# Two-layer modulated trunk: gated convolution, RWKV time mixing, squared-ReLU MLPs, final norm

A Trainium2 kernel in Tile, and a series of changes to it. Each change is traced through the code, then its result is given.

The kernel keeps the activations `x` in SBUF as eight 128×512 blocks (parked in DRAM from the start of layer 1 until `g == 1`) and streams weight tiles through the tag "raw", splitting each into a high and a low part so that three TensorE passes form one product in PSUM. Layer 0 is a gated convolution and an MLP; `ada_pump` meanwhile works through 80 units that build all of `mods` but `mods[0, 0]` and `mods[0, 1]`, with the products on VectorE and the sum over partitions on TensorE. Layer 1 starts with a chunked RWKV recurrence: a triangular inverse is formed per 64-step chunk, then `step` carries the state through eight chunks for four groups while generators fill in preparation and output work. The large tiles share `NBIG` = 36 slots of tag "b", the scratch tiles `NTMP` = 8 slots of tag "t". Semaphores follow from the tracked reads and writes of each tile, and a few `held` and `behind` edges fix the order around slot reuse.

## The inputs

The reference program's inputs, by name, type and shape:

~~~text
x: float32 [1, 512, 1024]
c: float32 [1, 1024]
norm_g: float32 [2, 2, 1024]
final_g: float32 [1024]
ada_w: float32 [2, 1024, 6144]
ada_b: float32 [2, 6144]
conv_w_in: float32 [1, 1024, 3072]
conv_w: float32 [1, 3, 1024]
conv_w_out: float32 [1, 1024, 1024]
rw_mu: float32 [1, 6, 1024]
rw_w_rkv: float32 [1, 3, 1024, 1024]
rw_w_o: float32 [1, 1024, 1024]
rw_w0: float32 [1, 1024]
rw_w1: float32 [1, 1024, 64]
rw_w2: float32 [1, 64, 1024]
rw_a0: float32 [1, 1024]
rw_a1: float32 [1, 1024, 64]
rw_a2: float32 [1, 64, 1024]
rw_g1: float32 [1, 1024, 160]
rw_g2: float32 [1, 160, 1024]
rw_k_k: float32 [1, 1024]
rw_k_a: float32 [1, 1024]
rw_r_k: float32 [1, 16, 64]
rw_ln_w: float32 [1, 1024]
rw_ln_b: float32 [1, 1024]
rw_v0: float32 [0, 1024]
rw_v1: float32 [0, 1024, 32]
rw_v2: float32 [0, 32, 1024]
mlp_w1: float32 [2, 1024, 4096]
mlp_w2: float32 [2, 4096, 1024]
~~~

## The kernel

This version passes the check below.

~~~python
import math
from contextlib import ExitStack
import concourse.bass as bass
import concourse.tile as tile
from concourse import mybir
from concourse.masks import make_identity
from concourse._compat import with_exitstack
F32 = mybir.dt.float32
F32R = mybir.dt.float32r
AF = mybir.ActivationFunctionType
ALU = mybir.AluOpType
PSUM = bass.MemoryType.PSUM
DRAM = bass.MemoryType.DRAM
P = 128
D = 1024
T = 512
KB = D // P
NFF = 4
C0 = math.exp(-0.5)
NBIG, NTMP, NRAW, NCV = 36, 8, 2, 3
NORM_EPS = 1e-6
GN_EPS = 64e-5
VEC = {n: i for i, n in enumerate(
    ["c", "ng00", "ng01", "ng10", "ng11", "fg"]
    + [f"ab{l}{v}" for l in range(2) for v in range(6)]
    + ["cw0", "cw1", "cw2"] + [f"mu{i}" for i in range(6)]
    + ["w0", "a0", "kk", "ka", "rk", "lnw", "lnb"])}
NVEC = len(VEC)
@with_exitstack
def trunk(ctx: ExitStack, tc: tile.TileContext, x_in, vec_in, ada0, ada, cin_a, wmain,
          l1_in, g1_in, l2_in, g2_in, out, stop=None):
    nc = tc.nc
    V, A, G, PE = nc.vector, nc.scalar, nc.gpsimd, nc.tensor
    const = ctx.enter_context(tc.tile_pool(name="const", bufs=1))
    ps = ctx.enter_context(tc.tile_pool(name="ps", bufs=8, space=PSUM))
    dram = ctx.enter_context(tc.tile_pool(name="dram", bufs=1, space=DRAM))
    pool = ctx.enter_context(tc.tile_pool(name="pool", bufs=1))
    cnt = [0]
    def uid():
        cnt[0] += 1
        return cnt[0]
    def bank(shape=(P, T)):
        return ps.tile(list(shape), F32, tag="ps", name=f"ps{uid()}")
    def sm(shape, bufs=2):
        return const.tile(list(shape), F32, tag="s" + "_".join(map(str, shape)), name=f"sm{uid()}", bufs=bufs)
    def big(shape=(P, 2, T), dt=F32R):
        return pool.tile(list(shape), dt, tag="b", name=f"b{uid()}", bufs=NBIG)
    def wtile(shape):
        return pool.tile(list(shape), F32R, tag="w", name=f"w{uid()}", bufs=2 * NCV)
    def tmp(dt=F32):
        return pool.tile([P, T], dt, tag="t", name=f"t{uid()}", bufs=NTMP)
    def pair():
        t = big()
        return t[:, 0], t[:, 1]
    def blocks():
        t = [big(dt=F32) for _ in range(KB // 2)]
        return [t[k // 2][:, k % 2] for k in range(KB)]
    x = blocks()
    vec = const.tile([P, NVEC * KB], F32, name="vec")
    for k in range(KB):
        nc.sync.dma_start(x[k], x_in[:, k * T:(k + 1) * T])
    nc.sync.dma_start(vec, vec_in)
    def vv(n, k=None):
        o = VEC[n] * KB
        return vec[:, o:o + KB] if k is None else vec[:, o + k:o + k + 1]
    ident = const.tile([P, P], F32, name="ident")
    make_identity(nc, ident)
    ones = const.tile([P, P], F32, name="ones")
    G.memset(ones, 1.0)
    epsn = const.tile([P, 1], F32, name="epsn")
    G.memset(epsn, NORM_EPS)
    epsg = const.tile([P, 1], F32, name="epsg")
    G.memset(epsg, GN_EPS)
    cact = const.tile([P, KB], F32, name="cact")
    A.activation(cact, vv("c"), AF.Sigmoid)
    V.tensor_tensor(cact, cact, vv("c"), op=ALU.mult)
    wst = dict(raw={}, cv={}, nraw=0, ncv=0, pos=0)
    NW = wmain.shape[0]
    def split(dst_hi, dst_lo, src, eng=None):
        A.copy(dst_hi, src)
        (eng or V).tensor_tensor(dst_lo, src, dst_hi.bitcast(F32), op=ALU.subtract)
    def raw(src, shape=(P, KB, P)):
        t = pool.tile(list(shape), F32, tag="raw", name=f"raw{uid()}", bufs=NRAW)
        nc.sync.dma_start(t, src)
        return t
    def w_raw(upto):
        while wst["nraw"] < min(upto, NW):
            i = wst["nraw"]
            wst["raw"][i] = raw(wmain[i].rearrange("p (k m) -> p k m", m=P))
            wst["nraw"] += 1
    def w_conv(upto):
        while wst["ncv"] < min(upto, NW):
            i = wst["ncv"]
            w_raw(i + 1)
            hi, lo = wtile((P, KB, P)), wtile((P, KB, P))
            split(hi, lo, wst["raw"].pop(i))
            wst["cv"][i] = (hi, lo)
            wst["ncv"] += 1
    def w_take(n):
        i = wst["pos"]
        wst["pos"] += n
        w_conv(i + n)
        return [wst["cv"].pop(i + q) for q in range(n)]
    def w_ahead():
        w_conv(wst["pos"] + NCV - 1)
        w_raw(wst["pos"] + NCV - 1 + NRAW - 1)
    FULL = slice(0, T)
    HALVES = [slice(0, T // 2), slice(T // 2, T)]
    def passes(dst, whi, wlo, ahi, alo, start, stop):
        PE.matmul(dst, whi, ahi, start=start, stop=False)
        PE.matmul(dst, whi, alo, start=False, stop=False)
        PE.matmul(dst, wlo, ahi, start=False, stop=stop)
    def linear(n, acts, halves=(FULL,)):
        ws = w_take(n)
        pt = [bank() for _ in range(n)]
        for sl in halves:
            for k in range(KB):
                hi, lo = acts[k]
                for i in range(n):
                    passes(pt[i][:, sl], ws[i][0][:, k, :], ws[i][1][:, k, :], hi[:, sl], lo[:, sl],
                           k == 0, k == KB - 1)
        w_ahead()
        return pt
    mods = {(l, v): const.tile([P, KB], F32, name=f"mod{l}{v}") for l in range(2) for v in range(6)}
    ada_units = [(l, v, hc, g) for l in range(2) for v in ((2, 3, 4, 5) if l == 0 else range(6))
                 for hc in range(2) for g in range(4)]
    ast = dict(raw={}, n=0, d=0, acc={})
    def ada_pump(n):
        for _ in range(n):
            if ast["n"] >= len(ada_units):
                return
            while ast["d"] < min(len(ada_units), ast["n"] + 2):
                ast["raw"][ast["d"]] = raw(ada[ast["d"]].rearrange("p (k m) -> p k m", m=T), (P, 2, T))
                ast["d"] += 1
            l, v, hc, g = ada_units[ast["n"]]
            t = ast["raw"].pop(ast["n"])
            if g == 0:
                ast["acc"][hc] = tmp()
            acc = ast["acc"][hc]
            for kk in range(2):
                k = 2 * g + kk
                if k == 0:
                    V.tensor_scalar(acc, t[:, kk], cact[:, k:k + 1], None, op0=ALU.mult)
                else:
                    V.scalar_tensor_tensor(acc, t[:, kk], cact[:, k:k + 1], acc, op0=ALU.mult, op1=ALU.add)
            if hc == 1 and g == 3:
                pt = bank((P, KB))
                for i in range(KB):
                    PE.matmul(pt[:, i:i + 1], ast["acc"][i // 4][:, (i % 4) * P:(i % 4 + 1) * P], ones[:, 0:1],
                              start=True, stop=True)
                V.tensor_tensor(mods[l, v], pt, vv(f"ab{l}{v}"), op=ALU.add)
            ast["n"] += 1
    def ada_until(l, v):
        want = max(i for i, u in enumerate(ada_units) if u[:2] == (l, v)) + 1
        ada_pump(max(0, want - ast["n"]))
    def add_sq(acc, k, sl):
        if k == 0:
            A.activation(acc[:, sl], x[k][:, sl], AF.Square)
        else:
            w = sl.stop - sl.start
            t = tmp()
            A.activation(t[:, :w], x[k][:, sl], AF.Square)
            V.tensor_tensor(acc[:, sl], acc[:, sl], t[:, :w], op=ALU.add)
    def new_acc():
        return tmp()
    def rstd_bcast(acc, sl):
        n = (sl.stop - sl.start) // P
        pt = bank((P, n))
        for i in range(n):
            o = sl.start + i * P
            PE.matmul(pt[:, i:i + 1], acc[:, o:o + P], ones[:, 0:1], start=True, stop=True)
        sd = sm((P, 4))
        A.activation(sd[:, :n], pt, AF.Sqrt, scale=1.0 / D, bias=epsn)
        V.reciprocal(sd[:, :n], sd[:, :n])
        dg = tmp().rearrange("p (n m) -> p n m", m=P)
        V.tensor_tensor(dg[:, :n, :], ident.unsqueeze(1).broadcast_to([P, n, P]),
                        sd[:, :n].unsqueeze(2).broadcast_to([P, n, P]), op=ALU.mult)
        pb = bank((P, n * P))
        PE.matmul(pb, ones, dg[:, :n, :], start=True, stop=True)
        return pb
    def h_block(k, sl, pb, g, sh, hi, lo=None):
        w = sl.stop - sl.start
        t = tmp()
        V.scalar_tensor_tensor(t[:, :w], x[k][:, sl], g[:, k:k + 1], pb, op0=ALU.mult, op1=ALU.mult)
        A.activation(hi[:, sl], t[:, :w], AF.Identity, bias=sh[:, k:k + 1])
        if lo is not None:
            V.scalar_tensor_tensor(lo[:, sl], t[:, :w], sh[:, k:k + 1], hi[:, sl].bitcast(F32),
                                   op0=ALU.add, op1=ALU.subtract)
    class Norm:
        def __init__(self, l, s, acc, split_h=True):
            self.l, self.s, self.acc, self.split_h, self.h = l, s, acc, split_h, None
        def half(self, sl):
            l, s = self.l, self.s
            if self.h is None:
                self.g = const.tile([P, KB], F32, name=f"gs{l}{s}")
                V.scalar_tensor_tensor(self.g, mods[l, 3 * s + 1], 1.0, vv(f"ng{l}{s}"), op0=ALU.add, op1=ALU.mult)
                self.h = [pair() for _ in range(KB)] if self.split_h else blocks()
            pb = rstd_bcast(self.acc, sl)
            for k in range(KB):
                hl = self.h[k] if self.split_h else (self.h[k],)
                h_block(k, sl, pb, self.g, mods[l, 3 * s], *hl)
    class FinalNorm:
        def __init__(self, acc):
            self.acc = acc
        def half(self, sl):
            pb = rstd_bcast(self.acc, sl)
            w = sl.stop - sl.start
            for k in range(KB):
                t = tmp()
                V.scalar_tensor_tensor(t[:, :w], x[k][:, sl], vv("fg", k), pb, op0=ALU.mult, op1=ALU.mult)
                nc.sync.dma_start(out[:, k * T + sl.start:k * T + sl.stop], t[:, :w])
    def dump():
        for k in range(KB):
            nc.sync.dma_start(out[:, k * T:(k + 1) * T], x[k])
    def residual(pt, m, sl, gt):
        V.scalar_tensor_tensor(x[m][:, sl], pt[:, sl], gt[:, m:m + 1], x[m][:, sl], op0=ALU.mult, op1=ALU.add)
    def out_linear(acts, gt, nxt, side=lambda: None):
        for m in range(KB - 2):
            pt = linear(1, acts)[0]
            residual(pt, m, FULL, gt)
            add_sq(nxt.acc, m, FULL)
            side()
        ws = w_take(2)
        pt = [bank(), bank()]
        for sl in HALVES:
            for i in range(2):
                for k in range(KB):
                    passes(pt[i][:, sl], ws[i][0][:, k, :], ws[i][1][:, k, :], acts[k][0][:, sl], acts[k][1][:, sl],
                           k == 0, k == KB - 1)
            for i in range(2):
                residual(pt[i], KB - 2 + i, sl, gt)
                add_sq(nxt.acc, KB - 2 + i, sl)
            if sl.start == 0:
                w_ahead()
            nxt.half(sl)
    def mlp(l, norm, mknext, side=lambda: None):
        gt = mods[l, 5]
        for q in range(NFF):
            hid = []
            while len(hid) < KB:
                first = q == 0 and not hid
                for pt in linear(3 if first else 1, norm.h, HALVES if first else (FULL,)):
                    r = tmp()
                    A.activation(r, pt, AF.Relu)
                    V.tensor_tensor(r, r, r, op=ALU.mult)
                    hid.append(pair())
                    split(*hid[-1], r)
                    side()
            if q < NFF - 1:
                for m in range(KB):
                    residual(linear(1, hid)[0], m, FULL, gt)
                    side()
            else:
                nxt = mknext(new_acc())
                out_linear(hid, gt, nxt, side)
        return nxt
    acc = new_acc()
    for k in range(KB):
        add_sq(acc, k, FULL)
    pb = rstd_bcast(acc, FULL)
    g0 = const.tile([P, KB], F32, name="gs00")
    h = []
    npre = 6
    pts = [bank() for _ in range(npre)]
    for k in range(KB):
        arw = [big((P, KB // 2, 2 * P), F32) for _ in range(2)]
        for i in range(2):
            nc.sync.dma_start(arw[i], ada0[k].rearrange("p (i k m) -> p i k m", i=2, m=2 * P)[:, i])
        wr = big((P, npre * P), F32)
        nc.sync.dma_start(wr, cin_a[k])
        aa = tmp()[:, :2 * P]
        for kk in range(KB):
            src = arw[kk // 4][:, kk % 4]
            if kk == 0:
                V.tensor_scalar(aa, src, cact[:, kk:kk + 1], None, op0=ALU.mult)
            else:
                V.scalar_tensor_tensor(aa, src, cact[:, kk:kk + 1], aa, op0=ALU.mult, op1=ALU.add)
        pm = bank((P, 2))
        for i in range(2):
            PE.matmul(pm[:, i:i + 1], aa[:, i * P:(i + 1) * P], ones[:, 0:1], start=True, stop=True)
        V.tensor_tensor(mods[0, 0][:, k:k + 1], pm[:, 0:1], vv("ab00", k), op=ALU.add)
        V.tensor_tensor(mods[0, 1][:, k:k + 1], pm[:, 1:2], vv("ab01", k), op=ALU.add)
        V.scalar_tensor_tensor(g0[:, k:k + 1], mods[0, 1][:, k:k + 1], 1.0, vv("ng00", k), op0=ALU.add, op1=ALU.mult)
        h.append(pair())
        h_block(k, FULL, pb, g0, mods[0, 0], *h[k])
        whi, wlo = big((P, npre * P)), big((P, npre * P))
        split(whi, wlo, wr, G)
        for i in range(npre):
            passes(pts[i], whi[:, i * P:(i + 1) * P], wlo[:, i * P:(i + 1) * P], *h[k], k == 0, k == KB - 1)
    w_ahead()
    ada_pump(1)
    ob = []
    for j in range(KB):
        pc, pv, pg = pts[3 * j:3 * j + 3] if j < 2 else [linear(1, h)[0] for _ in range(3)]
        cs = tmp()
        A.copy(cs, pc)
        u = tmp()
        V.tensor_tensor(u, cs, pv, op=ALU.mult)
        t = tmp()
        A.activation(t, u, AF.Identity, scale=vv("cw2", j))
        V.scalar_tensor_tensor(t[:, 1:], u[:, :T - 1], vv("cw1", j), t[:, 1:], op0=ALU.mult, op1=ALU.add)
        V.scalar_tensor_tensor(t[:, 2:], u[:, :T - 2], vv("cw0", j), t[:, 2:], op0=ALU.mult, op1=ALU.add)
        V.tensor_tensor(t, t, pg, op=ALU.mult)
        ob.append(pair())
        split(*ob[j], t)
        ada_pump(4)
    ada_until(0, 4)
    n01 = Norm(0, 1, new_acc())
    out_linear(ob, mods[0, 2], n01)
    if stop == "conv":
        return dump()
    n10 = mlp(0, n01, lambda acc: Norm(1, 0, acc, split_h=False), side=lambda: ada_pump(1))
    ada_until(1, 5)
    if stop == "mlp0":
        return dump()
    NCH = T // 64
    h = n10.h
    xs = dram.tile([P, KB, T], F32, name="xs")
    for k in range(KB):
        nc.sync.dma_start(xs[:, k], x[k])
    blk = const.tile([P, P], F32, name="blk")
    G.memset(blk, 0.0)
    G.memset(blk[0:64, 0:64], 1.0)
    G.memset(blk[64:, 64:], 1.0)
    cen = const.tile([P, P], F32, name="cen")
    V.scalar_tensor_tensor(cen, blk, -1.0 / 64, ident, op0=ALU.mult, op1=ALU.add)
    mk = const.tile([P, 2, P], F32, name="mk")
    G.memset(mk, 1.0)
    for i, op in ((0, ALU.is_gt), (1, ALU.is_ge)):
        G.affine_select(out=mk[:, i], in_=mk[:, i], pattern=[[1, P]], compare_op=op, fill=0.0, base=0,
                        channel_multiplier=-1)
    mask = const.tile([P, 2, 64], F32, name="mask")
    V.tensor_copy(mask[0:64], mk[0:64, :, 0:64])
    V.tensor_copy(mask[64:], mk[64:, :, 64:])
    cmask = const.tile([P, T], F32, name="cmask")
    G.memset(cmask, 1.0)
    G.memset(cmask.rearrange("p (c t) -> p c t", t=64)[:, :, 0:1], 0.0)
    omu = const.tile([P, KB], F32, name="omu")
    V.tensor_scalar(omu, vv("mu3"), -1.0, 1.0, op0=ALU.mult, op1=ALU.add)
    oka = const.tile([P, KB], F32, name="oka")
    V.tensor_scalar(oka, vv("ka"), -1.0, 1.0, op0=ALU.mult, op1=ALU.add)
    dh = blocks()
    def diff(k, sl):
        o = 1 if sl.start == 0 else 0
        V.tensor_tensor(dh[k][:, sl.start + o:sl.stop], h[k][:, sl.start + o - 1:sl.stop - 1],
                        h[k][:, sl.start + o:sl.stop], op=ALU.subtract)
        if o:
            A.activation(dh[k][:, 0:1], h[k][:, 0:1], AF.Identity, scale=-1.0)
    def mix(n, k, sl, hi, lo, first=False):
        w = sl.stop - sl.start
        t = tmp()
        if first:
            diff(k, sl)
        if n == 3:
            A.activation(t[:, :w], h[k][:, sl], AF.Identity, scale=omu[:, k:k + 1])
            V.scalar_tensor_tensor(t[:, 1:w], h[k][:, :w - 1], vv("mu3", k), t[:, 1:w], op0=ALU.mult, op1=ALU.add)
        else:
            V.scalar_tensor_tensor(t[:, :w], dh[k][:, sl], vv(f"mu{n}", k), h[k][:, sl], op0=ALU.mult, op1=ALU.add)
        split(hi[:, sl], lo[:, sl], t[:, :w])
    def mixed(n, halves=(FULL,), first=False):
        r = [pair() for _ in range(KB)]
        for sl in halves:
            for k in range(KB):
                mix(n, k, sl, *r[k], first)
        return r
    xk = mixed(2, HALVES, True)
    kb, ar = [], []
    kkps = bank((P, 4, KB, 2))
    while len(kb) < KB:
        for pt in (linear(1, xk) if kb else linear(3, xk, HALVES)):
            j = len(kb)
            kb.append(big(dt=F32))
            ar.append(big(dt=F32))
            A.copy(kb[j][:, 0], pt)
            A.activation(ar[j][:, 0], pt, AF.Identity, scale=vv("kk", j))
            sq = tmp()
            A.activation(sq, pt, AF.Square, scale=vv("kk", j))
            for b in range(4):
                PE.matmul(kkps[:, b, j, :], sq[:, b * P:(b + 1) * P], blk[:, 0:P:64], start=True, stop=True)
    rn = const.tile([P, 4, KB, 2], F32, name="rn")
    A.activation(rn, kkps, AF.Sqrt)
    V.tensor_scalar(rn, rn, 1e-12, None, op0=ALU.max)
    V.reciprocal(rn, rn)
    def narrow(src, ncol, rep):
        hi, lo = big((P, KB, P)), big((P, KB, P))
        for r in range(rep):
            split(hi[:, :, r * ncol:(r + 1) * ncol], lo[:, :, r * ncol:(r + 1) * ncol], src)
        return hi, lo
    l1r = raw(l1_in.rearrange("p (k m) -> p k m", m=P))
    lora = {}
    for n, o in ((1, 0), (4, 64)):
        wt = narrow(l1r[:, :, o:o + 64], 64, 2)
        pt = bank()
        for k in range(KB):
            t = pair()
            mix(n, k, FULL, *t)
            passes(pt, wt[0][:, k], wt[1][:, k], *t, k == 0, k == KB - 1)
        lora[n] = pt
    g1v = g1_in.rearrange("p (k m) -> p k m", m=160)
    ga = narrow(raw(g1v[:, :, 0:128]), 128, 1)
    gbr = raw(g1v[:, :, 128:160], (P, KB, 32))
    gb = narrow(gbr, 32, 4)
    pga, pgb = bank(), bank()
    for k in range(KB):
        t = pair()
        mix(5, k, FULL, *t)
        passes(pga, ga[0][:, k], ga[1][:, k], *t, k == 0, k == KB - 1)
        passes(pgb, gb[0][:, k], gb[1][:, k], *t, k == 0, k == KB - 1)
    def rows(t, r0, src):
        nc.sync.dma_start(t[r0:r0 + src.shape[0]], src)
    w2r, a2r = (pool.tile([P, D], F32, tag="raw", name=f"l2r{i}", bufs=NRAW) for i in range(2))
    for r in range(2):
        rows(w2r, 64 * r, l2_in[0:64])
        rows(a2r, 64 * r, l2_in[64:128])
    w2h, a2h, l2l = big((P, D)), big((P, D)), big((P, D))
    A.copy(w2h, w2r)
    A.copy(a2h, a2r)
    V.tensor_tensor(l2l[0:64], w2r[0:64], w2h[0:64].bitcast(F32), op=ALU.subtract)
    V.tensor_tensor(l2l[64:], a2r[64:], a2h[64:].bitcast(F32), op=ALU.subtract)
    wahl = big()
    wa, aa = wahl[:, 0], wahl[:, 1]
    wt = tmp()
    A.activation(wt, lora[1], AF.Tanh)
    A.copy(wa, wt)
    V.tensor_tensor(wa[64:], wt[64:], wa[64:].bitcast(F32), op=ALU.subtract)
    A.copy(aa, lora[4])
    V.tensor_tensor(aa[0:64], lora[4][0:64], aa[0:64].bitcast(F32), op=ALU.subtract)
    gahl = pair()
    gt_ = tmp()
    A.activation(gt_, pga, AF.Sigmoid)
    split(*gahl, gt_)
    gb3 = tmp(F32R)
    gt_ = tmp()
    A.activation(gt_[0:96], pgb[0:96], AF.Sigmoid)
    A.copy(gb3[0:96], gt_[0:96])
    V.tensor_tensor(gb3[32:64], gt_[32:64], gb3[32:64].bitcast(F32), op=ALU.subtract)
    g2r = raw(g2_in[0:P], (P, D))
    g2h, g2l = big((P, D)), big((P, D))
    split(g2h, g2l, g2r)
    g3r = pool.tile([P, D], F32, tag="raw", name="g3r", bufs=NRAW)
    for r in range(3):
        rows(g3r, 32 * r, g2_in[P:160])
    g3 = big((P, D))
    A.copy(g3[0:96], g3r[0:96])
    V.tensor_tensor(g3[64:96], g3r[64:96], g3[64:96].bitcast(F32), op=ALU.subtract)
    gs = dram.tile([P, KB, T], F32, name="gs")
    for j in range(KB):
        ms = slice(j * P, (j + 1) * P)
        pw, pa = bank(), bank()
        PE.matmul(pw, w2h[:, ms], wa, start=True, stop=False)
        PE.matmul(pw, l2l[0:64, ms], wa[0:64], start=False, stop=True)
        PE.matmul(pa, a2h[:, ms], aa, start=True, stop=False)
        PE.matmul(pa, l2l[64:, ms], aa[64:], start=False, stop=True)
        A.activation(ar[j][:, 1], pw, AF.Sigmoid, bias=vv("w0", j))
        A.activation(kb[j][:, 1], pa, AF.Sigmoid, bias=vv("a0", j))
    for j in range(KB):
        ms = slice(j * P, (j + 1) * P)
        pg = bank()
        passes(pg, g2h[:, ms], g2l[:, ms], *gahl, True, False)
        PE.matmul(pg, g3[0:96, ms], gb3[0:96], start=False, stop=True)
        gt_ = tmp()
        A.copy(gt_, pg)
        nc.sync.dma_start(gs[:, j], gt_)
    eend = []
    TT = [big((P, 16, 64), F32) for _ in range(4)]
    sc1 = dram.tile([P, 64, 64], F32, name="sc1")
    sc2 = dram.tile([2, P, 32, 32], F32, name="sc2")
    for j in range(KB):
        al, e, kt, bt = ar[j][:, 0], ar[j][:, 1], kb[j][:, 0], kb[j][:, 1]
        V.tensor_tensor_scan(e, cmask, e, 0.0, op0=ALU.mult, op1=ALU.add)
        ei = tmp()
        A.activation(ei, e, AF.Exp, scale=C0)
        A.activation(e, e, AF.Exp, scale=-C0)
        eend.append(const.tile([P, NCH], F32, name=f"eend{j}"))
        e3 = e.rearrange("p (c t) -> p c t", t=64)
        A.copy(eend[j], e3[:, :, 63])
        rb = tmp()
        A.copy(rb.rearrange("p (b h m) -> p b h m", b=4, h=2), rn[:, :, j, :].unsqueeze(3).broadcast_to([P, 4, 2, 64]))
        pb = bank()
        for b in range(4):
            PE.matmul(pb[:, b * P:(b + 1) * P], rb[:, b * P:(b + 1) * P], ident, start=True, stop=True)
        V.tensor_tensor(al, al, pb, op=ALU.mult)
        m = tmp()
        A.activation(m, bt, AF.Identity, scale=vv("ka", j), bias=oka[:, j:j + 1])
        V.tensor_tensor(bt, bt, ei, op=ALU.mult)
        V.scalar_tensor_tensor(bt, al, -1.0, bt, op0=ALU.mult, op1=ALU.mult)
        al3 = al.rearrange("p (c t) -> p c t", t=64)
        V.tensor_tensor(al3[:, :, 1:], al3[:, :, 1:], e3[:, :, :63], op=ALU.mult)
        V.tensor_tensor(m, m, ei, op=ALU.mult)
        V.tensor_tensor(kt, kt, m, op=ALU.mult)
        pab = bank((P, NCH, 64))
        for c in range(NCH):
            for hh in range(2):
                hr, cs = slice(64 * hh, 64 * hh + 64), slice(64 * c, 64 * c + 64)
                PE.matmul(pab[hr, c], bt[hr, cs], al[hr, cs], start=True, stop=True)
        o = 8 * (j % 2)
        V.tensor_tensor(TT[j // 2][:, o:o + 8], pab, mask[:, 0].unsqueeze(1).broadcast_to([P, NCH, 64]), op=ALU.mult)
        nc.sync.dma_start(sc1.rearrange("(j g r) s t -> (r s) j g t", j=KB, r=2)[:, j], TT[j // 2][:, o:o + 8])
    xr = mixed(0)
    for j in range(KB):
        V.tensor_tensor(ar[j][:, 1], ar[j][:, 1], linear(1, xr)[0], op=ALU.mult)
    Xs = []
    for q in range(2):
        X = big((P, 32, 32), F32)
        nc.sync.dma_start(X, sc1[:, 32 * q:32 * q + 32, 32 * q:32 * q + 32])
        Xs.append(X)
    tms = [tmp() for _ in range(3)]
    for t in range(30, 0, -1):
        for eng, q, c0, c1, tm in ((V, 0, 0, 32, tms[0]), (V, 1, 0, 24, tms[1]), (G, 1, 24, 32, tms[2])):
            X, c0 = Xs[q], max(c0, t + 1)
            if c0 < c1:
                w = c1 - c0
                tv = tm[:, :t * w].rearrange("p (s c) -> p s c", c=w)
                eng.tensor_tensor(tv, X[:, :t, t:t + 1].broadcast_to([P, t, w]),
                                  X[:, t:t + 1, c0:c1].broadcast_to([P, t, w]), op=ALU.mult)
                eng.tensor_tensor(X[:, :t, c0:c1], X[:, :t, c0:c1], tv, op=ALU.add)
    for q in range(2):
        X = Xs[q]
        G.memset(X.rearrange("p s t -> p (s t)")[:, 0:1024:33], 1.0)
        nc.sync.dma_start(sc2[q], X)
        for par in range(2):
            o = 64 * par + 32 * q
            for g in range(4):
                nc.sync.dma_start(TT[g][o:o + 32, :, 32 * q:32 * q + 32],
                                  sc2[q].rearrange("(g u r) s c -> s r g u c", r=2, g=4)[:, par, g])
    xv = mixed(3)
    vt = blocks()
    for j in range(KB):
        v_last = A.copy(vt[j], linear(1, xv)[0])
    for g in range(4):
        T1 = tmp().rearrange("p (u t) -> p u t", t=32)
        V.transpose(T1, TT[g][:, :, 0:32])
        pw = bank((P, 16, 32))
        for u in range(16):
            for o in (0, 64):
                PE.matmul(pw[o + 32:o + 64, u], TT[g][o:o + 32, u, 32:], T1[o:o + 32, u], start=True, stop=True)
        W1 = tmp().rearrange("p (u t) -> p u t", t=32)
        for o in (0, 64):
            A.copy(W1[o + 32:o + 64], pw[o + 32:o + 64])
        pt = bank((P, 16, 32))
        for u in range(16):
            for o in (0, 64):
                PE.matmul(pt[o:o + 32, u], W1[o + 32:o + 64, u], TT[g][o + 32:o + 64, u, 32:], start=True, stop=True)
        for o in (0, 64):
            A.copy(TT[g][o:o + 32, :, 32:], pt[o:o + 32])
    def rows_of(hh, other=False):
        o = 64 * (hh ^ other)
        return slice(o, o + 64)
    cuts = [slice(64 * c, 64 * c + 64) for c in range(NCH)]
    He, Arb, BK, SV, pY = {}, {}, {}, {}, {}
    ob = [None] * KB
    gate = [v_last]
    def held(ins):
        behind(ins, gate[0])
    def behind(ins, other):
        tc.add_manual_dep(ins.ins, other.ins.name, mybir.DependencyInfo(mybir.DependencyClass.NoSync,
                                                                        mybir.DependencyReason.DATA), reason="slots")
    def group_tiles(g):
        for hh in range(2):
            BK[g, hh] = big((P, 2, NCH, 64), F32)
            SV[g, hh] = big((P, 2, NCH, 64), F32)
            held(G.memset(SV[g, hh][rows_of(hh), :, 0], 0.0))
        Arb[g] = big((P, 2, NCH, 64), F32)
    def prestage(j):
        g, p = j // 2, j % 2
        al, rt, kt, bt = ar[j][:, 0], ar[j][:, 1], kb[j][:, 0], kb[j][:, 1]
        H = He[j], ar[j]
        bo = tmp()
        V.scalar_tensor_tensor(bo, rt, vv("rk", j), kt, op0=ALU.mult, op1=ALU.mult)
        prb = bank((P, NCH, 64))
        for c in range(NCH):
            for hh in range(2):
                r = rows_of(hh)
                PE.matmul(prb[r, c], bt[r, cuts[c]], H[hh][r, 1, cuts[c]], start=True, stop=True)
            if c % 2:
                yield 0.45
        held(V.tensor_tensor(Arb[g][:, p], prb, mask[:, 1].unsqueeze(1).broadcast_to([P, NCH, 64]), op=ALU.mult))
        for q in range(2):
            pk = bank((P, 4, 2, 64))
            for c in range(4):
                for hh in range(2):
                    r = rows_of(hh)
                    cs = cuts[4 * q + c]
                    PE.matmul(pk[rows_of(hh, True), c], kt[r, cs], H[hh][r, :, cs], start=True, stop=True)
                if c % 2:
                    yield 0.67
            for hh in range(2):
                o = rows_of(hh, True)
                dst = H[hh][o].rearrange("p n (c t) -> p n c t", t=64)[:, :, 4 * q:4 * q + 4]
                V.tensor_tensor(dst, pk[o].rearrange("p c n t -> p n c t"),
                                mask[o].unsqueeze(2).broadcast_to([64, 2, 4, 64]), op=ALU.mult)
        kbv = kb[j].rearrange("p n (c t) -> p n c t", t=64)
        V.tensor_tensor(kbv, kbv, eend[j].unsqueeze(1).unsqueeze(3).broadcast_to([P, 2, NCH, 64]), op=ALU.mult)
        for n, src in ((2, vt[j]), (0, bt), (1, kt)):
            pt = bank((P, 4, P))
            for b in range(4):
                if n < 2:
                    PE.transpose(out=pt[:, b], in_=src[:, b * P:(b + 1) * P], identity=ident)
                else:
                    PE.matmul(pt[:, b], src[:, b * P:(b + 1) * P], cen, start=True, stop=True)
            st = tmp().rearrange("p (b f) -> p b f", f=P)
            A.copy(st, pt)
            for hh in range(2):
                dst = (BK if n < 2 else SV)[g, hh][rows_of(hh, n > 0), p].rearrange("p (b r) f -> p b r f", r=2)
                for par in range(2):
                    held(nc.sync.dma_start(dst[:, :, par], st[rows_of(par), :, 64 * hh:64 * hh + 64]))
            yield 0.6 if n < 2 else 0.85
        pbn = bank()
        PE.matmul(pbn, blk, bo, start=True, stop=True)
        V.tensor_tensor(vt[j], vt[j], pbn, op=ALU.mult)
        yield 0.86
    def step(g, c, fill, extra):
        js = (2 * g, 2 * g + 1)
        H = lambda p, hh: He[js[p]] if hh == 0 else ar[js[p]]
        if c == 0:
            for p in range(2):
                pY[js[p]] = bank()
        pt = bank((P, 4, 2, 64))
        for p in range(2):
            for hh in range(2):
                PE.matmul(pt[rows_of(hh), 0, p], H(p, hh)[:, 0, cuts[c]], SV[g, hh][:, p, c], start=True, stop=True)
        W = pool.tile([P, 2, 64], F32, tag="wc", name=f"wc{uid()}", bufs=2)
        wc = V.tensor_copy(W, pt[:, 0])
        if c == 0:
            gate[0] = wc
        UV = pool.tile([P, 2, 2, 64], F32, tag="uv", name=f"uv{uid()}", bufs=3)
        for hh in range(2):
            o = rows_of(hh, True)
            behind(A.copy(UV[o, hh], SV[g, hh][o, :, c]), wc)
        fill(0.45)
        for p in range(2):
            for hh in range(2):
                r = rows_of(hh)
                PE.matmul(pt[r, 1, p], TT[g][r, 8 * p + c], W[r, p], start=True, stop=True)
        V.tensor_copy(UV[0:64, 0], pt[0:64, 1])
        A.copy(UV[64:, 1], pt[64:, 1])
        fill(0.45)
        if c < NCH - 1:
            for p in range(2):
                for hh in range(2):
                    PE.matmul(pt[rows_of(hh), 2, p], BK[g, hh][:, p, c], UV[:, hh, p], start=True, stop=True)
            for p in range(2):
                for hh in range(2):
                    r = rows_of(hh)
                    V.scalar_tensor_tensor(SV[g, hh][r, p, c + 1], SV[g, hh][r, p, c], eend[js[p]][r, c:c + 1],
                                           pt[r, 2, p], op0=ALU.mult, op1=ALU.add)
        for p in range(2):
            for hh in range(2):
                r = rows_of(hh)
                PE.matmul(pY[js[p]][r, cuts[c]], SV[g, hh][:, p, c], H(p, hh)[:, 1, cuts[c]], start=True, stop=False)
                PE.matmul(pY[js[p]][r, cuts[c]], UV[r, hh, p], Arb[g][r, p, c], start=False, stop=True)
        fill(extra)
    def post(j):
        yw, sq, gt_ = tmp(), tmp(), tmp()
        held(nc.sync.dma_start(gt_, gs[:, j]))
        A.activation(sq, pY[j], AF.Square, scale=0.125)
        A.activation(yw, pY[j], AF.Identity, scale=vv("lnw", j))
        yield 0
        pv = bank()
        PE.matmul(pv, blk, sq, start=True, stop=True)
        A.activation(sq, pv, AF.Sqrt, bias=epsg)
        for b in range(4):
            bs = slice(b * P, (b + 1) * P)
            V.reciprocal(sq[:, bs], sq[:, bs])
        V.tensor_tensor(yw, yw, sq, op=ALU.mult)
        V.scalar_tensor_tensor(yw, yw, vv("lnb", j), vt[j], op0=ALU.add, op1=ALU.add)
        V.tensor_tensor(yw, yw, gt_, op=ALU.mult)
        ob[j] = pair()
        split(*ob[j], yw)
        yield 0.86
    def o_part(g, nxt=None):
        ws = w_take(2)
        gt = mods[1, 2]
        def mm(pt, m, sl):
            for i in range(2):
                hi, lo = ob[2 * g + i]
                passes(pt[:, sl], ws[i][0][:, m], ws[i][1][:, m], hi[:, sl], lo[:, sl], i == 0, i == 1)
        last = nxt is not None
        for m in range(KB - 2 * last):
            pt = bank()
            mm(pt, m, FULL)
            residual(pt, m, FULL, gt)
            if last:
                add_sq(nxt.acc, m, FULL)
            yield 1.3
        if last:
            pt = [bank(), bank()]
            for sl in HALVES:
                for i in range(2):
                    mm(pt[i], KB - 2 + i, sl)
                for i in range(2):
                    residual(pt[i], KB - 2 + i, sl, gt)
                    add_sq(nxt.acc, KB - 2 + i, sl)
                if sl.start == 0:
                    w_ahead()
                nxt.half(sl)
        else:
            w_conv(wst["pos"] + 2)
    def chain(*gens):
        for gn in gens:
            yield from gn
    def filler(gens):
        gn, left = chain(*gens), [0.0]
        def fill(budget):
            left[0] += budget
            while left[0] > 0:
                c = next(gn, None)
                if c is None:
                    return
                left[0] -= c
        return fill
    NG = KB // 2
    def begin(g):
        group_tiles(g)
        for p in range(2):
            j = 2 * g + p
            He[j] = big(dt=F32)
            held(nc.sync.dma_start(He[j][0:64], ar[j][0:64]))
    begin(0)
    filler([prestage(0), prestage(1)])(1e9)
    with tc.manual_schedule(engines={mybir.EngineType.PE}):
        for g in range(NG):
            cost, gens = 0.0, []
            if g:
                gens += [post(2 * g - 2), post(2 * g - 1)]
                cost += 1.7
            if g + 1 < NG:
                gens += [prestage(2 * g + 2), prestage(2 * g + 3)]
                cost += 2 * 7.3
            if 0 < g < NG - 1:
                gens += [o_part(g - 1)]
                cost += 10.4
            fill = filler(gens)
            step(g, 0, lambda _: None, 0.0)
            if g + 1 < NG:
                begin(g + 1)
            if g == 1:
                x[:] = blocks()
                for k in range(KB):
                    held(nc.sync.dma_start(x[k], xs[:, k]))
            for c in range(1, NCH):
                step(g, c, fill, max(0.0, cost / (NCH - 1) - 0.9))
            fill(1e9)
        filler([post(KB - 2), post(KB - 1), o_part(NG - 2)])(1e9)
    n11 = Norm(1, 1, new_acc())
    filler([o_part(NG - 1, n11)])(1e9)
    if stop == "rwkv":
        return dump()
    mlp(1, n11, lambda acc: FinalNorm(acc))
    if stop == "mlp1":
        return dump()
_INS = ["x", "vec", "ada0", "ada", "cin_a", "wmain", "l1", "g1", "l2", "g2"]
def _layout(inp):
    import numpy as np
    f = lambda n: np.asarray(inp[n])
    d = {}
    d["x"] = f("x")[0].T.reshape(KB, P, T).transpose(1, 0, 2).reshape(P, KB * T)
    vs = {"c": f("c")[0], "ng00": f("norm_g")[0, 0], "ng01": f("norm_g")[0, 1], "ng10": f("norm_g")[1, 0],
          "ng11": f("norm_g")[1, 1], "fg": f("final_g"),
          "w0": f("rw_w0")[0], "a0": f("rw_a0")[0], "kk": f("rw_k_k")[0], "ka": f("rw_k_a")[0],
          "rk": f("rw_r_k")[0].reshape(-1), "lnw": f("rw_ln_w")[0], "lnb": f("rw_ln_b")[0]}
    for l in range(2):
        for v in range(6):
            vs[f"ab{l}{v}"] = f("ada_b")[l, v * D:(v + 1) * D]
    for i in range(3):
        vs[f"cw{i}"] = f("conv_w")[0, i]
    for i in range(6):
        vs[f"mu{i}"] = f("rw_mu")[0, i]
    d["vec"] = np.concatenate([vs[n].reshape(KB, P).T for n in VEC], axis=1)
    aw = f("ada_w").reshape(2, KB, P, 6, D)
    d["ada0"] = np.stack([aw[0, :, :, 0], aw[0, :, :, 1]], 2).reshape(KB, P, 2, KB, P) \
        .transpose(3, 1, 0, 2, 4).reshape(KB, P, KB * 2 * P)
    un = []
    for l in range(2):
        for v in ((2, 3, 4, 5) if l == 0 else range(6)):
            for hc in range(2):
                for g in range(4):
                    un.append(aw[l, 2 * g:2 * g + 2, :, v, hc * T:(hc + 1) * T].transpose(1, 0, 2).reshape(P, 2 * T))
    d["ada"] = np.stack(un)
    def cols(w):
        m = w.shape[1] // P
        return w.reshape(KB, P, m, P).transpose(2, 1, 0, 3).reshape(m, P, KB * P)
    ci = cols(f("conv_w_in")[0])
    order = [ci[s * KB + j] for j in range(KB) for s in (1, 2, 0)]
    pre = np.stack(order[:6]).reshape(6, P, KB, P)
    d["cin_a"] = pre.transpose(2, 1, 0, 3).reshape(KB, P, 6 * P)
    tiles = order[6:]
    tiles += list(cols(f("conv_w_out")[0]))
    def mlp(l):
        up = cols(f("mlp_w1")[l])
        r = []
        for q in range(NFF):
            r += list(up[q * KB:(q + 1) * KB])
            r += list(cols(f("mlp_w2")[l, q * D:(q + 1) * D]))
        return r
    tiles += mlp(0)
    for i in (1, 0, 2):
        tiles += list(cols(f("rw_w_rkv")[0, i]))
    tiles += list(f("rw_w_o")[0].reshape(KB, P, D))
    tiles += mlp(1)
    d["wmain"] = np.stack(tiles)
    d["l1"] = np.stack([f("rw_w1")[0], f("rw_a1")[0]], 1).reshape(KB, P, 2 * 64).transpose(1, 0, 2).reshape(P, KB * 128)
    d["g1"] = f("rw_g1")[0].reshape(KB, P, 160).transpose(1, 0, 2).reshape(P, KB * 160)
    d["l2"] = np.concatenate([f("rw_w2")[0], f("rw_a2")[0]], 0)
    d["g2"] = f("rw_g2")[0]
    return {k: np.ascontiguousarray(d[k]) for k in _INS}
def kernel(**inputs):
    import numpy as _np
    import concourse.bacc as _bacc
    from concourse.bass_utils import run_bass_kernel_spmd as _run
    nc = _bacc.Bacc("TRN2", target_bir_lowering=False, num_devices=1)
    arrays, args = {}, []
    for n, a in _layout(inputs).items():
        arrays[f"in_{n}"] = a
        args.append(nc.dram_tensor(f"in_{n}", a.shape, mybir.dt.from_np(a.dtype), kind="ExternalInput").ap())
    args.append(nc.dram_tensor("out_0", (P, KB * T), F32, kind="ExternalOutput").ap())
    with tile.TileContext(nc) as tc:
        trunk(tc, *args)
    r = _run(nc, [arrays], core_ids=[0])
    o = r.results[0]["out_0"]
    return _np.ascontiguousarray(o.reshape(P, KB, T).transpose(2, 1, 0).reshape(1, T, D))
~~~

## The check

Each version is built for the chip and then run in the instruction-level simulator with its race detector on. The run must end, and the outputs must be finite and agree with the reference within bounds. A version can fail by a data race (a PSUM bank conflict among them), a semaphore race, a deadlock, NaN or inf, wrong values, a read of memory that it has not written, or a refusal by the build. The simulator fills memory that was never written with NaN and refuses most reads of bytes that still belong to an earlier tile. Tile gives a tile its slot at its first write; tiles of one tag take their slots in the order in which the code first writes them, while other ready work may be reordered; a deadlock over slots is found when the kernel is built.

## Change 1, to the kernel above

~~~diff
--- before.py
+++ after.py
@@ -74,6 +74,8 @@
     cact = const.tile([P, KB], F32, name="cact")
     A.activation(cact, vv("c"), AF.Sigmoid)
     V.tensor_tensor(cact, cact, vv("c"), op=ALU.mult)
+    jk, ac = tmp(), const.tile([P, 1], F32, name="acx")
+    A.activation(jk, x[0], AF.Identity, accum_out=ac)
     wst = dict(raw={}, cv={}, nraw=0, ncv=0, pos=0)
     NW = wmain.shape[0]
     def split(dst_hi, dst_lo, src, eng=None):
@@ -130,7 +132,9 @@
             if ast["n"] >= len(ada_units):
                 return
             while ast["d"] < min(len(ada_units), ast["n"] + 2):
-                ast["raw"][ast["d"]] = raw(ada[ast["d"]].rearrange("p (k m) -> p k m", m=T), (P, 2, T))
+                t = big(dt=F32)
+                nc.sync.dma_start(t, ada[ast["d"]].rearrange("p (k m) -> p k m", m=T))
+                ast["raw"][ast["d"]] = t
                 ast["d"] += 1
             l, v, hc, g = ada_units[ast["n"]]
             t = ast["raw"].pop(ast["n"])
~~~

The change adds an `AF.Identity` activation of `x[0]` into a new tile `jk` with `accum_out=ac`, and `ada_pump` now loads its `ada` units into `big` tiles instead of `raw` tiles. Two things are to be checked: whether the `NBIG` slots of tag "b" cover the `ada_pump` tiles beside every other live `big` tile, and whether `accum_out=ac` needs no earlier contents of `ac`.

Each `ada` unit takes one `big` tile of 4 KiB, and `while ast["d"] < min(len(ada_units), ast["n"] + 2)` keeps at most two loaded. Beside them the convolution loop holds 4 tiles of `x`, 8 of `h` and 8 of `ob`, which makes 22 of 36. `mlp(0, ...)` holds 4 of `x`, 8 of `norm.h` and, with two generations of `hid` overlapping, 16 more, which makes 30. The pump consumes 1 + 8 × 4 = 33 of the 80 units before `mlp` and the other 47 within the 48 `side` calls of `q` 0 to 2, so the RWKV part meets none of these tiles. Their readers need `cact`, the earlier adds into `acc` and a "t" slot for it, and none of these waits for a later "b" tile, so the slots come back.

The activation reads `x[0]`, which the `x_in` load fills, and writes `jk` whole; no line reads `jk`, so its "t" slot comes back. The Trainium skill's page on ScalarE activation tables says that results are added along the free dimension into the engine's accumulator. `ac` only receives that sum, so its unwritten bytes are not read.

Verdict: it passes the check.

Result: the version passed the check.

## Change 2, to the kernel above

~~~diff
--- before.py
+++ after.py
@@ -473,9 +473,10 @@
         A.activation(e, e, AF.Exp, scale=-C0)
         eend.append(const.tile([P, NCH], F32, name=f"eend{j}"))
         e3 = e.rearrange("p (c t) -> p c t", t=64)
-        A.copy(eend[j], e3[:, :, 63])
+        V.tensor_copy(eend[j], e3[:, :, 63])
         rb = tmp()
-        A.copy(rb.rearrange("p (b h m) -> p b h m", b=4, h=2), rn[:, :, j, :].unsqueeze(3).broadcast_to([P, 4, 2, 64]))
+        V.tensor_copy(rb.rearrange("p (b h m) -> p b h m", b=4, h=2),
+                      rn[:, :, j, :].unsqueeze(3).broadcast_to([P, 4, 2, 64]))
         pb = bank()
         for b in range(4):
             PE.matmul(pb[:, b * P:(b + 1) * P], rb[:, b * P:(b + 1) * P], ident, start=True, stop=True)
@@ -499,24 +500,19 @@
     xr = mixed(0)
     for j in range(KB):
         V.tensor_tensor(ar[j][:, 1], ar[j][:, 1], linear(1, xr)[0], op=ALU.mult)
-    Xs = []
     for q in range(2):
-        X = big((P, 32, 32), F32)
-        nc.sync.dma_start(X, sc1[:, 32 * q:32 * q + 32, 32 * q:32 * q + 32])
-        Xs.append(X)
-    tms = [tmp() for _ in range(3)]
-    for t in range(30, 0, -1):
-        for eng, q, c0, c1, tm in ((V, 0, 0, 32, tms[0]), (V, 1, 0, 24, tms[1]), (G, 1, 24, 32, tms[2])):
-            X, c0 = Xs[q], max(c0, t + 1)
-            if c0 < c1:
-                w = c1 - c0
-                tv = tm[:, :t * w].rearrange("p (s c) -> p s c", c=w)
-                eng.tensor_tensor(tv, X[:, :t, t:t + 1].broadcast_to([P, t, w]),
-                                  X[:, t:t + 1, c0:c1].broadcast_to([P, t, w]), op=ALU.mult)
-                eng.tensor_tensor(X[:, :t, c0:c1], X[:, :t, c0:c1], tv, op=ALU.add)
-    for q in range(2):
-        X = Xs[q]
+        eng = V if q == 0 else G
+        Lu, X = big((P, 32, 32), F32), big((P, 32, 32), F32)
+        nc.sync.dma_start(Lu, sc1[:, 32 * q:32 * q + 32, 32 * q:32 * q + 32])
+        G.memset(X, 0.0)
         G.memset(X.rearrange("p s t -> p (s t)")[:, 0:1024:33], 1.0)
+        tm = const.tile([P, 16 * 17], F32, name=f"tm{q}")
+        for t in range(31, 0, -1):
+            w = 32 - t
+            tv = tm[:, :t * w].rearrange("p (s c) -> p s c", c=w)
+            eng.tensor_tensor(tv, Lu[:, :t, t:t + 1].broadcast_to([P, t, w]), X[:, t:t + 1, t:].broadcast_to([P, t, w]),
+                              op=ALU.mult)
+            eng.tensor_tensor(X[:, :t, t:], X[:, :t, t:], tv, op=ALU.add)
         nc.sync.dma_start(sc2[q], X)
         for par in range(2):
             o = 64 * par + 32 * q
~~~

The change moves two copies to the vector engine and builds each 32×32 inverse in a fresh `X` from a separate `Lu`, one engine per `q`, with scratch `tm`. Two things are to be checked: whether row `t` of `X` is final when step `t` reads it, and whether SBUF and the slots of tag "b" hold the added `Lu`, `X` and `tm`.

`mk[:, 0]` keeps columns above the row index, so `Lu` is strictly upper triangular, and two `G.memset` calls make `X` the identity. Step `t` writes rows `:t`, columns `t:`. With `t` falling from 31, the steps above `t` have added every `Lu[t, t'] * X[t', c]` to row `t`, and steps from `t` down leave that row alone. Row `t` is therefore final when read, and `X[t, t]` = 1 brings in `Lu` itself.

`tm` needs at most 16 × 16 = 256 of its 272 elements. The tags of `pool` take 144 + 24 + 16 + 8 + 1 + 3 = 196 KiB, the constants just under 8 KiB and the two `tm` 2176 bytes, inside the 208 KiB that the Trainium skill's SBUF page calls usable.

At `mixed(0)`, `h`, `dh`, `kb`, `ar`, `TT` and `xr` hold 4 + 4 + 8 + 8 + 4 + 8 = 36 slots. `dh` is last read there, and its 4 slots serve two `Lu` and two `X`. `xv` follows on the 8 of `xr`, `vt` on the 4 of `h`, last read in `mixed(3)`. No release waits for the tiles that take its slots.

Verdict: it passes the check.

Result: the version passed the check.

## Change 3, to the kernel above

~~~diff
--- before.py
+++ after.py
@@ -303,7 +303,7 @@
         V.tensor_tensor(t, t, pg, op=ALU.mult)
         ob.append(pair())
         split(*ob[j], t)
-        ada_pump(4)
+        ada_pump(3)
     ada_until(0, 4)
     n01 = Norm(0, 1, new_acc())
     out_linear(ob, mods[0, 2], n01)
~~~

The change lowers the `ada_pump` count per iteration of the convolution loop from 4 to 3, leaving more units to the `side` calls in `mlp`. Two things are to be checked: whether `mods[0, 5]` is written before the first `residual` in `mlp(0, ...)` reads it, and whether the "raw" and "t" slots held by pending `ada_pump` units leave enough for the surrounding code.

The pump has done 1 + 8 × 3 = 25 units when the convolution loop ends, so units 0 to 23, which are `mods[0, 2]` to `mods[0, 4]`, are complete and `ada_until(0, 4)` adds none. `mods[0, 5]` is written in unit 31. In `mlp(0, ...)` the `hid` loop of `q` 0 calls `side` eight times before the first `residual`; the seventh call brings the count to 32 and writes it. The read follows the write in code, and the tracked dependency orders them. The remaining 48 units finish by the seventh `side` of `q` 3, before `out_linear` needs `mods[1, 0]` and `mods[1, 1]`.

Each pump call leaves at most one `ada` tile loaded, and `w_ahead` at most one weight tile: the two "raw" slots. A further load waits for a `split` or for two `V` operations, and neither reads the waiting tile. In tag "t" the pending units hold at most two `acc` tiles; with `cs`, `u` and `t` that is 5 of 8. At `n01`, 25 units leave one `acc` pending beside `nxt.acc` and the short-lived scratch tiles.

Verdict: it passes the check.

Result: the version passed the check.
